# A change to a kernel

A Trainium2 kernel in Tile for eight cores. Each change is traced through the code before it is run; then its result is given, and at the end why.

## The inputs

From the reference program:

~~~python
D_MODEL = 1024
BATCH = 1
SEQ = 1024
DEPTH = 2
CHUNK = 64
N_META = 16
N_PAD = CHUNK - N_META
N_MIXERS = 2
RMS_EPS = 1e-6
L2_EPS = 1e-6
GDN_QK_HEADS = 8
GDN_V_HEADS = 16
GDN_HEAD_DIM = 128
GDN_CONV = 4
GDN_KEY_DIM = GDN_QK_HEADS * GDN_HEAD_DIM
GDN_VAL_DIM = GDN_V_HEADS * GDN_HEAD_DIM
GDN_QKV_DIM = 2 * GDN_KEY_DIM + GDN_VAL_DIM
GDN_IN = GDN_QKV_DIM + GDN_VAL_DIM + 2 * GDN_V_HEADS
ML_HEADS = 4
ML_QK_DIM = 128
ML_V_DIM = 256
ML_GATE_CAP = 15.0
ML_QK_TOT = ML_HEADS * ML_QK_DIM
ML_V_TOT = ML_HEADS * ML_V_DIM
ML_IN = 2 * ML_QK_TOT + 2 * ML_V_TOT + 2 * ML_HEADS
FFN_DIM = 2816
FFN_CONV = 3
N_GDN_LAYERS = (DEPTH + 1) // 2
N_ML_LAYERS = DEPTH // 2
kernel_name = "hybrid_gdn_mlstm_convffn_trunk"
_drawn_inputs = setup_float32
def setup_float32(seed: int = 0) -> dict:
    key = jax.random.key(0)
    ks = jax.random.split(key, 20)
    f32 = jnp.float32
    nrm = lambda k, shape, s: jax.random.normal(k, shape, f32) * s
    x = nrm(ks[0], (BATCH, SEQ, D_MODEL), 1.0)
    meta_tokens = nrm(ks[1], (N_META, D_MODEL), 1.0)
    norm_w = 1.0 + nrm(ks[2], (DEPTH, 4, D_MODEL), 0.05)
    gdn_w_in = nrm(ks[3], (N_GDN_LAYERS, D_MODEL, GDN_IN), D_MODEL ** -0.5)
    gdn_conv_w = nrm(ks[4], (N_GDN_LAYERS, GDN_CONV, GDN_QKV_DIM), GDN_CONV ** -0.5)
    gdn_a_log = jnp.log(jax.random.uniform(ks[5], (N_GDN_LAYERS, GDN_V_HEADS), f32, 1.0, 16.0))
    dt = jnp.exp(jax.random.uniform(ks[6], (N_GDN_LAYERS, GDN_V_HEADS), f32, np.log(1e-3), np.log(1e-1)))
    gdn_dt_bias = dt + jnp.log(-jnp.expm1(-dt))
    gdn_norm_w = 1.0 + nrm(ks[7], (N_GDN_LAYERS, GDN_HEAD_DIM), 0.05)
    gdn_w_out = nrm(ks[8], (N_GDN_LAYERS, GDN_VAL_DIM, D_MODEL), GDN_VAL_DIM ** -0.5)
    ml_w_in = nrm(ks[9], (N_ML_LAYERS, D_MODEL, ML_IN), D_MODEL ** -0.5)
    ig_b = nrm(ks[10], (N_ML_LAYERS, ML_HEADS), 0.1)
    fg_b = jnp.linspace(3.0, 6.0, ML_HEADS, dtype=f32)[None] + nrm(ks[11], (N_ML_LAYERS, ML_HEADS), 0.1)
    ml_gate_b = jnp.concatenate([ig_b, fg_b], -1)
    ml_norm_w = 1.0 + nrm(ks[12], (N_ML_LAYERS, ML_V_TOT), 0.05)
    ml_w_out = nrm(ks[13], (N_ML_LAYERS, ML_V_TOT, D_MODEL), ML_V_TOT ** -0.5)
    ffn_w_up = nrm(ks[14], (DEPTH, D_MODEL, 2 * FFN_DIM), D_MODEL ** -0.5)
    ffn_conv_w = nrm(ks[15], (DEPTH, FFN_CONV, 2 * FFN_DIM), FFN_CONV ** -0.5)
    ffn_conv_b = nrm(ks[16], (DEPTH, 2 * FFN_DIM), 0.01)
    ffn_w_down = nrm(ks[17], (DEPTH, FFN_DIM, D_MODEL), FFN_DIM ** -0.5)
    return {"x": x, "meta_tokens": meta_tokens, "norm_w": norm_w,
            "gdn_w_in": gdn_w_in, "gdn_conv_w": gdn_conv_w, "gdn_a_log": gdn_a_log,
            "gdn_dt_bias": gdn_dt_bias, "gdn_norm_w": gdn_norm_w, "gdn_w_out": gdn_w_out,
            "ml_w_in": ml_w_in, "ml_gate_b": ml_gate_b, "ml_norm_w": ml_norm_w, "ml_w_out": ml_w_out,
            "ffn_w_up": ffn_w_up, "ffn_conv_w": ffn_conv_w, "ffn_conv_b": ffn_conv_b, "ffn_w_down": ffn_w_down}
def setup_float32(seed=0):
    import zlib
    import numpy as np
    out = dict(_drawn_inputs(seed))
    spreads = {}
    factors = {'ffn_conv_b': 4.202}
    for name, (base, spread) in spreads.items():
        noise = np.random.default_rng([zlib.crc32(name.encode()), seed]).standard_normal(out[name].shape)
        drawn = base * np.exp(spread * noise) if base else spread * noise
        out[name] = __import__('jax').numpy.asarray(drawn.astype(out[name].dtype))
    for name, factor in factors.items():
        out[name] = (out[name] * factor).astype(out[name].dtype)
    return out
def setup_inputs():
    return {k: jnp.asarray(v).astype(jnp.bfloat16) for k, v in setup_float32(0).items()}
~~~

## The kernel

This version passes the check below. Parts that the changes do not touch are left out, as marked.

~~~python
import math
import concourse.bass as bass
from concourse import mybir
F32 = mybir.dt.float32
BF = mybir.dt.bfloat16
AF = mybir.ActivationFunctionType
OP = mybir.AluOpType
D = 1024
NM = 16
EPS = 1e-6
HALF = 512
FF = 352
def input_shard_spec():
    return {}
def kernel(tc, ins, outs):
    nc = tc.nc
    out = outs[0]
    G = [list(range(8))]
    pid = nc.partition_id()
    V, S, P, T, Q = nc.vector, nc.scalar, nc.gpsimd, nc.tensor, nc.sync
    from contextlib import ExitStack
    es = ExitStack()
    cst = es.enter_context(tc.sbuf_pool(name="cst", bufs=1))
    wp = es.enter_context(tc.sbuf_pool(name="wp", bufs=1))
    res = es.enter_context(tc.sbuf_pool(name="res", bufs=1))
    psm = es.enter_context(tc.psum_pool(name="psm", bufs=1))
    pin_ins = [None]
    last_silu = [None]
    last_lnexp = [None]
    def nosync(a, b):
        tc.add_manual_dep(a.ins, b.ins.name, mybir.DependencyInfo(mybir.DependencyClass.NoSync, mybir.DependencyReason.DATA), reason="act table order")
    def pin():
        i = S.preload_act_table_set("natural_log_exp_and_others")
        if last_silu[0] is not None:
            nosync(i, last_silu[0])
        pin_ins[0] = i
    def act(o, i, f, **kw):
        r = S.activation(o, i, f, **kw)
        if f == AF.Silu:
            if last_lnexp[0] is not None:
                nosync(r, last_lnexp[0])
            last_silu[0] = r
        elif f in (AF.Ln, AF.Exp):
            if pin_ins[0] is not None:
                nosync(r, pin_ins[0])
            last_lnexp[0] = r
        return r
    def mm_ps(dt=F32, n=512):
        return psm.tile([128, n], dt, name="mm", tag="mm", bufs=5)
    def sm_ps():
        return psm.tile([128, 512], F32, name="sm", tag="sm", bufs=1)
    def acc_ps(i):
        return psm.tile([128, 512], F32, name=f"acc{i}", tag=f"acc{i}", bufs=1)
    x2 = ins["x"][0]
    xpool = ExitStack()
    xp = xpool.enter_context(tc.sbuf_pool(name="xp", bufs=1, side="right"))
    xt = []
    for t in range(8):
        a = xp.tile([128, D], BF, name=f"xt{t}", tag="xt", bufs=4)
        Q.dma_start(out=a[:], in_=x2[128 * t:128 * (t + 1), :])
        xt.append(a)
        if t == 0:
            xm = xp.tile([16, D], BF, name="xm")
            Q.dma_start(out=xm[:], in_=ins["meta_tokens"][:, :])
            nwr = xp.tile([64, 128], BF, name="nwr")
            Q.dma_start(out=nwr[:], in_=ins["norm_w"].rearrange("i n (k p) -> (i n k) p", p=128))
    win = xp.tile([128, 8, 772], BF, name="win")
    gw = ins["gdn_w_in"][0]
    def wsl(ap2, c0, n):
        return ap2[:, bass.ds(c0, n)].rearrange("(k p) c -> p k c", p=128)
    Q.dma_start(out=win[:, :, 0:128], in_=wsl(gw, pid * 128, 128))
    Q.dma_start(out=win[:, :, 128:256], in_=wsl(gw, pid * 128 + 1024, 128))
    gall = xp.tile([128, 8, 32], BF, name="gall")
    Q.dma_start(out=gall[:], in_=gw[:, 6144:6176].rearrange("(k p) c -> p k c", p=128))
    cwr = xp.tile([4, 512], BF, name="cwr")
    cw = ins["gdn_conv_w"][0]
    Q.dma_start(out=cwr[:, 0:128], in_=cw[:, bass.ds(pid * 128, 128)])
    Q.dma_start(out=cwr[:, 128:256], in_=cw[:, bass.ds(pid * 128 + 1024, 128)])
    Q.dma_start(out=cwr[:, 256:512], in_=cw[:, bass.ds(pid * 256 + 2048, 256)])
    alb = xp.tile([128, 16], BF, name="alb")
    dtb = xp.tile([128, 16], BF, name="dtb")
    Q.dma_start(out=alb[:], in_=ins["gdn_a_log"][0].partition_broadcast(128))
    Q.dma_start(out=dtb[:], in_=ins["gdn_dt_bias"][0].partition_broadcast(128))
    Q.dma_start(out=win[:, :, 256:512], in_=wsl(gw, pid * 256 + 2048, 256))
    Q.dma_start(out=win[:, :, 512:768], in_=wsl(gw, pid * 256 + 4096, 256))
    gnr = xp.tile([2, 128], BF, name="gnr")
    Q.dma_start(out=gnr[0:1, :], in_=ins["gdn_norm_w"][0:1, :])
    Q.dma_start(out=gnr[1:2, :], in_=ins["ml_norm_w"][0:1, bass.ds(pid * 128, 128)])
    xo = xp.tile([128, D], BF, name="xo")
    Q.dma_start(out=xo[0:64, :], in_=x2[bass.ds(pid * 64, 64), :])
    Q.dma_start(out=xo[64:128, :], in_=x2[bass.ds(pid * 64 + 512, 64), :])
    mo = xp.tile([2, D], BF, name="mo")
    Q.dma_start(out=mo[:], in_=ins["meta_tokens"][bass.ds(pid * 2, 2), :])
    fr = []
    for i in range(2):
        a = xp.tile([4, 704], BF, name=f"fr{i}")
        for u in range(2):
            Q.dma_start(out=a[0:3, u * FF:(u + 1) * FF], in_=ins["ffn_conv_w"][i][:, bass.ds(pid * FF + u * 2816, FF)])
            Q.dma_start(out=a[3:4, u * FF:(u + 1) * FF], in_=ins["ffn_conv_b"][i:i + 1, bass.ds(pid * FF + u * 2816, FF)])
        fr.append(a)
    wout = wp.tile([128, 16, D], BF, name="wout", tag="wout")
    wo = ins["gdn_w_out"][0].rearrange("(k p) d -> p k d", p=128)
    for i in range(4):
        Q.dma_start(out=wout[:, 4 * i:4 * i + 4, :], in_=wo[:, 4 * i:4 * i + 4, :])
    def load_up(i):
        w = wp.tile([128, 8, 704], BF, name=f"wup{i}", tag="wup")
        u = ins["ffn_w_up"][i]
        Q.dma_start(out=w[:, :, 0:FF], in_=wsl(u, pid * FF, FF))
        Q.dma_start(out=w[:, :, FF:704], in_=wsl(u, pid * FF + 2816, FF))
        return w
    JS = [(0, 128), (128, 128), (256, 96)]
    def load_down(i):
        w = wlate.tile([128, 3, 8, D], BF, name=f"wd{i}", tag="wd")
        u = ins["ffn_w_down"][i].rearrange("(s c) d -> c s d", c=FF)
        for j, (c0, n) in enumerate(JS):
            for h in range(2):
                Q.dma_start(out=w[0:n, j, 4 * h:4 * h + 4, :], in_=u[c0:c0 + n, 4 * h:4 * h + 4, :])
        return w
    wup0 = load_up(0)
    mlw = ins["ml_w_in"][0]
    hd = pid // 2
    mall = cst.tile([128, 8, 8], BF, name="mall")
    Q.dma_start(out=mall[:], in_=mlw[:, 3072:3080].rearrange("(k p) c -> p k c", p=128))
    mgb = cst.tile([128, 8], BF, name="mgb")
    Q.dma_start(out=mgb[:], in_=ins["ml_gate_b"][0].partition_broadcast(128))
    pin()
    ident = cst.tile([128, 128], BF, name="ident")
    identf = cst.tile([128, 128], F32, name="identf")
    triU = cst.tile([128, 128], F32, name="triU")
    strL = cst.tile([128, 128], F32, name="strL")
    strLb = cst.tile([128, 128], BF, name="strLb")
    triUb = cst.tile([128, 128], BF, name="triUb")
    blk = cst.tile([128, 4, 32], BF, name="blk")
    lmc = cst.tile([128, 5, 32], BF, name="lmc")
    x2m = cst.tile([128, 32], BF, name="x2m")
    mneg = cst.tile([128, 4, 128], BF, name="mneg")
    mnegf = cst.tile([128, 128], F32, name="mnegf")
    ones = cst.tile([128, 128], BF, name="ones")
    onesf = cst.tile([128, 128], F32, name="onesf")
    vmask = cst.tile([128, 9], F32, name="vmask")
    eps_t = cst.tile([128, 1], F32, name="eps_t")
    qsc_t = cst.tile([128, 1], F32, name="qsc_t")
# ... lines 143 to 145 left out
    V.memset(qsc_t[:], -0.5 * math.log(128.0))
    def sel(ap, pattern, base, cm, op, fill):
        P.affine_select(out=ap, in_=ap, compare_op=op, fill=fill, base=base, pattern=pattern, channel_multiplier=cm)
    for t_ in (ident, identf):
        V.memset(t_[:], 0.0)
# ... lines 151 to 162 left out
    for s in (1, 2, 4, 8, 16, 32, 64):
        m = cst.tile([128, 128], BF, name=f"lm{s}")
# ... lines 165 to 181 left out
    nwc = cst.tile([128, 64], F32, name="nwc")
# ... lines 183 to 185 left out
    colw = cst.tile([128, 18], F32, name="colw")
# ... lines 187 to 193 left out
    for i in range(2):
        c = cst.tile([128, 6, 4], F32, name=f"fcw{i}")
# ... lines 196 to 204 left out
    def nw(i, n, k):
        return nwc[:, (i * 4 + n) * 8 + k:(i * 4 + n) * 8 + k + 1]
    P.tensor_copy(win[:, :, 768:770], gall[:, :, bass.ds(pid * 2, 2)])
    P.tensor_copy(win[:, :, 770:772], gall[:, :, bass.ds(pid * 2 + 16, 2)])
    for k in range(8):
        V.tensor_scalar(out=win[:, k, :], in0=win[:, k, :], scalar1=nw(0, 0, k), scalar2=None, op0=OP.mult)
    gbt = cst.tile([128, 2], F32, name="gbt")
    def prep_ml():
        Q.dma_start(out=mwin[:, :, 0:128], in_=wsl(mlw, hd * 128, 128))
        Q.dma_start(out=mwin[:, :, 128:256], in_=wsl(mlw, hd * 128 + 512, 128))
        Q.dma_start(out=mwin[:, :, 256:384], in_=wsl(mlw, pid * 128 + 1024, 128))
        Q.dma_start(out=mwin[:, :, 384:512], in_=wsl(mlw, pid * 128 + 2048, 128))
        P.tensor_copy(wmg[:, :, 0:1], mall[:, :, bass.ds(hd, 1)])
        P.tensor_copy(wmg[:, :, 1:2], mall[:, :, bass.ds(hd + 4, 1)])
        P.tensor_copy(gbt[:, 0:1], mgb[:, bass.ds(hd, 1)])
        P.tensor_copy(gbt[:, 1:2], mgb[:, bass.ds(hd + 4, 1)])
        for k in range(8):
            V.tensor_scalar(out=mwin[:, k, :], in0=mwin[:, k, :], scalar1=nw(1, 0, k), scalar2=None, op0=OP.mult)
            V.tensor_scalar(out=wmg[:, k, :], in0=wmg[:, k, :], scalar1=nw(1, 0, k), scalar2=None, op0=OP.mult)
    def fold_up(w, i):
        for k in range(8):
            V.tensor_scalar(out=w[:, k, :], in0=w[:, k, :], scalar1=nw(i, 2, k), scalar2=None, op0=OP.mult)
    def rsqrt_act(dst, src, n_mean, bias2=0.0, tmp=None):
        p = src.shape[0]
        tmp = src if tmp is None else tmp
        act(tmp, src, AF.Ln, bias=eps_t[0:p, :], scale=1.0 / n_mean)
        act(dst, tmp, AF.Exp, bias=bias2, scale=-0.5)
    gp = ExitStack()
    g1 = gp.enter_context(tc.sbuf_pool(name="g1", bufs=1))
    hT = xp.tile([128, 8, 1040], BF, name="hT")
    ssx = cst.tile([128, 9], F32, name="ssx")
    rsx = cst.tile([128, 9], F32, name="rsx")
    V.memset(ssx[:], 1.0)
    tlist = [(xm, 16, 0)] + [(xt[t], 128, t + 1) for t in range(8)]
    for grp in ([0, 1, 2], [3, 4], [5, 6], [7, 8]):
        for ti in grp:
            a, p, c = tlist[ti]
            junk = xp.tile([128, D], BF, name="junk", tag="junk", bufs=1)
# ... lines 243 to 248 left out
        for ti in grp:
            a, p, c = tlist[ti]
            xn = xp.tile([128, D], BF, name="xn", tag="xn", bufs=2)
            V.tensor_scalar(out=xn[0:p, :], in0=a[0:p, :], scalar1=rsx[0:p, c:c + 1], scalar2=None, op0=OP.mult)
            ps = mm_ps(BF, 1024)
            pv = ps[:].rearrange("p (k t) -> p k t", k=8)
# ... lines 255 to 261 left out
    NA, NB = 66, 64
    hsA = res.tile([128, 8, NA], F32, name="hsA")
    hsB = res.tile([128, 8, NB], F32, name="hsB")
    def load_res():
        for kk in range(1):
            ps = mm_ps(BF, 1024)
            pv = ps[:].rearrange("p (k t) -> p k t", k=8)
            for k in range(8):
                T.transpose(pv[:, k, :], xo[:, 128 * k:128 * k + 128], ident[:])
            V.tensor_copy(hsA[:, :, 0:64], pv[:, :, 0:64])
            V.tensor_copy(hsB[:], pv[:, :, 64:128])
            ps = mm_ps(BF, 1024)
            pv = ps[:, 0:16].rearrange("p (k t) -> p k t", k=8)
            for k in range(8):
                T.transpose(pv[:, k, :], mo[:, 128 * k:128 * k + 128], ident[0:2, 0:2])
            V.tensor_copy(hsA[:, :, 64:66], pv[:, :, :])
    GRP = [(0, 16), (16, 512), (528, 512)]
    def proj_mm(ps, c0, M, col, n):
        for k in range(8):
            T.matmul(ps[0:M, 0:n], win[:, k, c0:c0 + M], hT[:, k, col:col + n], start=(k == 0), stop=(k == 7))
    dg = xp.tile([128, 16, 128], BF, name="dg")
    for i in range(16):
        V.tensor_scalar(out=dg[:, i, :], in0=ident[:], scalar1=colw[:, i:i + 1], scalar2=None, op0=OP.mult)
    kq = g1.tile([128, 9, 2, 128], BF, name="kq")
    vT = g1.tile([128, 9, 2, 128], BF, name="vT")
    V.memset(kq[:, 0, :, :], 0.0)
    V.memset(vT[:, 0, :, :], 0.0)
    zs = g1.tile([128, 2, 1040], BF, name="zs")
    raws = []
    for ct in range(4):
        raws.append(None)
    def grid(t, sl, gi):
        if gi == 0:
            return t[:, 0, sl, 0:16]
        return t[:, 1 + 4 * (gi - 1):5 + 4 * (gi - 1), sl, :]
    sil = xp.tile([128, 2, 1040], BF, name="sil")
    for ct in (1, 0, 2, 3):
        raws[ct] = xp.tile([128, 1043], BF, name="raw", tag="raw", bufs=2)
# ... lines 300 to 322 left out
    gsb = g1.tile([128, 9, 4], F32, name="gsb")
# ... lines 324 to 327 left out
    for ct in (1, 0):
        for gi, (c0, n) in enumerate(GRP):
            sq = g1.tile([128, 512], BF, name="sq", tag="sq", bufs=2)
# ... lines 331 to 333 left out
            rb = g1.tile([128, 512], BF, name="rb", tag="rb", bufs=2)
# ... lines 335 to 341 left out
    beta = g1.tile([128, 9, 2], F32, name="beta")
    nbeta = g1.tile([128, 9, 2], F32, name="nbeta")
    gcol = g1.tile([128, 9, 2], F32, name="gcol")
    gt1 = g1.tile([128, 9, 2], F32, name="gt1")
    gt2 = g1.tile([128, 9, 2], F32, name="gt2")
    alv = g1.tile([128, 2], F32, name="alv")
    dtv = g1.tile([128, 2], F32, name="dtv")
# ... lines 349 to 351 left out
    act(gt1[:], gsb[:, :, 0:2], AF.Exp, scale=-1.0)
    V.tensor_scalar(out=gt1[:], in0=gt1[:], scalar1=1.0, scalar2=None, op0=OP.add)
    V.reciprocal(beta[:], gt1[:])
    V.tensor_scalar(out=nbeta[:], in0=beta[:], scalar1=-1.0, scalar2=None, op0=OP.mult)
    bc9 = lambda a: a[:].unsqueeze(1).to_broadcast([128, 9, 2])
    V.tensor_tensor(out=gt1[:], in0=gsb[:, :, 2:4], in1=bc9(dtv), op=OP.add)
    act(gt2[:], gt1[:], AF.Abs)
    act(gt2[:], gt2[:], AF.Exp, scale=-1.0)
    act(gt2[:], gt2[:], AF.Ln, bias=1.0)
    V.tensor_scalar(out=gt1[:], in0=gt1[:], scalar1=0.0, scalar2=None, op0=OP.max)
    V.tensor_add(gt1[:], gt1[:], gt2[:])
    V.tensor_tensor(out=gt1[:], in0=gt1[:], in1=bc9(alv), op=OP.mult)
    V.scalar_tensor_tensor(out=gcol[:], in0=gt1[:], scalar=-1.0, in1=vmask[:].unsqueeze(2).to_broadcast([128, 9, 2]), op0=OP.mult, op1=OP.mult)
# ... lines 365 to 368 left out
    ghl = g1.tile([128, 2, 18], F32, name="ghl")
    ghb = g1.tile([128, 18], BF, name="ghb")
# ... lines 371 to 373 left out
    eg = g1.tile([128, 36], F32, name="eg")
    act(eg[:], ps[:, 0:36], AF.Exp)
    bexp = g1.tile([128, 18], F32, name="bexp")
    V.tensor_mul(bexp[:], beta[:].rearrange("p c h -> p (c h)"), eg[:, 0:18])
    betaf = beta[:].rearrange("p c h -> p (c h)")
    nbf = nbeta[:].rearrange("p c h -> p (c h)")
    for h in range(2):
        for gi, (c0, n) in enumerate(GRP):
            ps = mm_ps()
            proj_mm(ps, 512 + 128 * h, 128, c0, n)
            S.copy(zs[:, h, c0:c0 + n], ps[:, 0:n])
    load_res()
    xpool.close()
    rA = res.tile([128, 8, 2, NA], BF, name="rA")
    rB = res.tile([128, 8, 2, NB], BF, name="rB")
    oA = [res.tile([128, 8, NA], BF, name=f"oA{h}") for h in range(2)]
    oB = [res.tile([128, 8, NB], BF, name=f"oB{h}") for h in range(2)]
    oraw = g1.tile([128, 2, 1040], BF, name="oraw")
    St = [None]
    def a2a(dst, src):
        with tc.collective(replica_groups=G, shared_outs=[d for d in dst], sems=len(dst)) as cc:
            incs = []
            for i, (d, s) in enumerate(zip(dst, src)):
                incs.append(cc.remote_dma_broadcast_einops(d, s, remote_sem=cc.sems[i], rearrange="R p S f -> S p R f"))
            for i, d in enumerate(dst):
                cc.wait_inc(cc.sems[i], incs[i], acquire=[d])
    def bc(ap, shape):
        return ap.to_broadcast(shape)
    def chunk_prep(cs, g2):
        n_c = len(cs)
        nm = 2 * n_c
        m0 = 2 * cs[0]
        W = nm * 128
        kta = g2.tile([128, 4, 256], BF, name="kta", tag="kta", bufs=4)
        uw = g2.tile([128, 4, 256], BF, name="uw", tag="uw", bufs=4)
        PcT = g2.tile([128, 4, 128], BF, name="PcT", tag="PcT", bufs=4)
        qe = g2.tile([128, 4, 128], BF, name="qe", tag="qe", bufs=4)
        gtri = g2.tile([128, 2, 4, 128], BF, name="gtri", tag="gtri", bufs=3)
        for i, c in enumerate(cs):
            CH[c] = (kta, uw, PcT, qe, 2 * i)
        for i in range(nm):
            for e in range(2):
                V.tensor_scalar(out=gtri[:, e, i, :], in0=triUb[:], scalar1=ghl[:, e, m0 + i:m0 + i + 1], scalar2=None, op0=OP.mult)
        gtf = [gtri[:, e].rearrange("p m t -> p (m t)")[:, 0:W] for e in range(2)]
        ps = mm_ps()
        T.matmul(ps[:, 0:W], strLb[:], gtf[0], start=True, stop=False)
        T.matmul(ps[:, 0:W], strLb[:], gtf[1], start=False, stop=False)
        T.matmul(ps[:, 0:W], ident[:], mneg[:].rearrange("p m t -> p (m t)")[:, 0:W], start=False, stop=True)
        decT = g2.tile([128, 4, 128], BF, name="decT", tag="decT", bufs=3)
        dTf = decT[:].rearrange("p m t -> p (m t)")
        act(dTf[:, 0:W], ps[:, 0:W], AF.Exp)
        yield
        ps = mm_ps()
        T.matmul(ps[:, 0:W], ones[:], gtf[0], start=True, stop=False)
        T.matmul(ps[:, 0:W], ones[:], gtf[1], start=False, stop=True)
        eGb = g2.tile([128, 4, 128], BF, name="eGb", tag="eGb", bufs=3)
        gt = g2.tile([128, 4], F32, name="gt", tag="gt", bufs=4)
        act(eGb[:].rearrange("p m t -> p (m t)")[:, 0:W], ps[:, 0:W], AF.Exp)
        act(gt[:, 0:nm], ps[:, 0:W].rearrange("p (m t) -> p m t", t=128)[:, :, 127], AF.Exp)
        yield
        ps = mm_ps()
        pv = ps[:].rearrange("p (c a t) -> p c a t", c=2, a=2)
        for i, c in enumerate(cs):
            T.matmul(ps[:, 256 * i:256 * i + 256], kq[:, c, 0, :], kq[:, c, :, :].rearrange("p a t -> p (a t)"), start=True, stop=True)
        kks = g2.tile([128, 2, 128], BF, name="kks", tag="kks", bufs=3)
        V.tensor_tensor(out=kks[:, 0:n_c, :], in0=pv[:, 0:n_c, 0, :], in1=bc(strL[:].unsqueeze(1), [128, n_c, 128]), op=OP.mult)
        ktav = kta[:, 0:nm, :].rearrange("p (c h) t -> p c h t", h=2)
        dv4 = decT[:].rearrange("p (c h) t -> p c h t", h=2)[:, 0:n_c]
        V.tensor_tensor(out=ktav[:, :, :, 128:256], in0=bc(pv[:, 0:n_c, 1, :].unsqueeze(2), [128, n_c, 2, 128]), in1=dv4, op=OP.mult)
        yield
        pst = mm_ps(BF, 1024)
        for i in range(nm):
            T.transpose(pst[:, 128 * i:128 * i + 128], decT[:, i, :], ident[:])
        Nn = g2.tile([128, 4, 128], BF, name="Nn", tag="Nn", bufs=3)
        for i in range(nm):
            V.scalar_tensor_tensor(out=Nn[:, i, :], in0=pst[:, 128 * i:128 * i + 128], scalar=nbf[:, m0 + i:m0 + i + 1], in1=kks[:, i // 2, :], op0=OP.mult, op1=OP.mult)
        V.tensor_tensor(out=Nn[:, 0:nm, :], in0=Nn[:, 0:nm, :], in1=bc(ident[:].unsqueeze(1), [128, nm, 128]), op=OP.add)
        yield
        def t4(name, bufs):
            return g2.tile([128, 4, 128], BF, name=name, tag=name, bufs=bufs)
        def tc_(name, bufs):
            return g2.tile([128, 4, 32], BF, name=name, tag=name, bufs=bufs)
        def expand(o, c):
            V.tensor_tensor(out=o[:, 0:nm].rearrange("p m (b t) -> p m b t", b=4), in0=bc(c[:, 0:nm].unsqueeze(2), [128, nm, 4, 32]),
                            in1=bc(blk[:].unsqueeze(1), [128, nm, 4, 32]), op=OP.mult)
        def mv(p, w):
            return p[:, 0:nm * w].rearrange("p (m t) -> p m t", t=w)
        fl_ = lambda t_: t_[:].rearrange("p m t -> p (m t)")
        Nbd = t4("Nbd", 3)
        V.tensor_tensor(out=Nbd[:, 0:nm], in0=Nn[:, 0:nm], in1=bc(blk[:].rearrange("p b t -> p (b t)").unsqueeze(1), [128, nm, 128]), op=OP.mult)
        Xc = tc_("Xc", 6)
        for q in range(4):
            qs = slice(32 * q, 32 * q + 32)
            V.tensor_tensor(out=Xc[qs, 0:nm], in0=Nn[qs, 0:nm, qs], in1=bc(x2m[qs].unsqueeze(1), [32, nm, 32]), op=OP.mult)
        Tc = tc_("Tc", 6)
        V.transpose(fl_(Tc)[:, 0:32 * nm], fl_(Xc)[:, 0:32 * nm])
        Xb = t4("Xb", 6)
        expand(Xb, Xc)
        yield
        pst = mm_ps(BF, 1024)
        for i, c in enumerate(cs):
            T.transpose(pst[:, 128 * i:128 * i + 128], kq[:, c, 0, :], ident[:])
            for h in range(2):
                j = 2 + 2 * i + h
                T.transpose(pst[:, 128 * j:128 * j + 128], vT[:, c, h, :], ident[:])
        rhsb = g2.tile([128, 4, 256], BF, name="rhsb", tag="rhsb", bufs=3)
        for i in range(nm):
            kp = pst[:, 128 * (i // 2):128 * (i // 2) + 128]
            vp = pst[:, 256 + 128 * i:384 + 128 * i]
            S.mul(rhsb[:, i, 128:256], kp, bexp[:, m0 + i:m0 + i + 1])
            S.mul(rhsb[:, i, 0:128], vp, betaf[:, m0 + i:m0 + i + 1])
            S.mul(kta[:, i, 0:128], kp, eg[:, 18 + m0 + i:19 + m0 + i])
        yield
        for li_, s in enumerate((2, 4, 8, 16)):
            ps = mm_ps()
            for i in range(nm):
                T.matmul(ps[:, 32 * i:32 * i + 32], Nbd[:, i, :], Tc[:, i, :], start=True, stop=True)
            Yc = tc_("Yc", 3)
            V.tensor_tensor(out=Yc[:, 0:nm], in0=mv(ps, 32), in1=bc(lmc[:, li_ + 1, :].unsqueeze(1), [128, nm, 32]), op=OP.mult)
            ps = mm_ps()
            for i in range(nm):
                T.matmul(ps[:, 32 * i:32 * i + 32], Xb[:, i, :], Yc[:, i, :], start=True, stop=True)
            Tc = tc_("Tc", 6)
            S.copy(fl_(Tc)[:, 0:32 * nm], ps[:, 0:32 * nm])
            Xc = tc_("Xc", 6)
            V.transpose(fl_(Xc)[:, 0:32 * nm], fl_(Tc)[:, 0:32 * nm])
            Xb = t4("Xb", 6)
            expand(Xb, Xc)
            yield
        qd = g2.tile([128, 4, 128], BF, name="qd", tag="qd", bufs=3)
        for i, c in enumerate(cs):
            V.tensor_tensor(out=qd[:, 2 * i:2 * i + 2, :], in0=bc(kq[:, c, 1, :].unsqueeze(1), [128, 2, 128]), in1=eGb[:, 2 * i:2 * i + 2, :], op=OP.mult)
        Tb = t4("Tb", 6)
        expand(Tb, Tc)
        for s in (32, 64):
            ps = mm_ps()
            for i in range(nm):
                T.matmul(ps[:, 128 * i:128 * i + 128], Nn[:, i, :], Tb[:, i, :], start=True, stop=True)
            Y = t4("Y", 3)
            V.tensor_tensor(out=Y[:, 0:nm], in0=mv(ps, 128), in1=bc(lmask[s][:].unsqueeze(1), [128, nm, 128]), op=OP.mult)
            yield
            ps2 = mm_ps()
            for i in range(nm):
                T.matmul(ps2[:, 128 * i:128 * i + 128], Xb[:, i, :], Y[:, i, :], start=True, stop=True)
            Tb = t4("Tb", 6)
            S.copy(fl_(Tb)[:, 0:W], ps2[:, 0:W])
            if s == 32:
                ps3 = mm_ps()
                for i in range(nm):
                    T.matmul(ps3[:, 128 * i:128 * i + 128], Y[:, i, :], Xb[:, i, :], start=True, stop=True)
                Xb = t4("Xb", 6)
                S.copy(fl_(Xb)[:, 0:W], ps3[:, 0:W])
            yield
        Tm = Tb
        for i, c in enumerate(cs):
            ps = mm_ps()
            for h in range(2):
                T.matmul(ps[:, 256 * h:256 * h + 256], Tm[:, 2 * i + h, :], rhsb[:, 2 * i + h, :], start=True, stop=True)
            m = 2 * i
            S.copy(uw[:, m:m + 2, :].rearrange("p m t -> p (m t)"), ps[:])
            ps = mm_ps()
            for h in range(2):
                T.matmul(ps[:, 256 * h:256 * h + 256], uw[:, m + h, 128:256], kta[:, m + h, :], start=True, stop=True)
            pv = ps[:].rearrange("p (h t) -> p h t", h=2)
            for h in range(2):
                V.scalar_tensor_tensor(out=PcT[:, m + h, :], in0=ident[:], scalar=gt[:, 2 * i + h:2 * i + h + 1], in1=pv[:, h, 0:128], op0=OP.mult, op1=OP.subtract)
            V.tensor_tensor(out=qe[:, m:m + 2, :], in0=qd[:, 2 * i:2 * i + 2, :], in1=pv[:, :, 128:256], op=OP.subtract)
            yield
    CH = {}
    def scan(cs):
        for c in cs:
            kta, uw, PcT, qe, m = CH[c]
            if c < 8:
                ps = acc_ps(0)
                for h in range(2):
                    sl = slice(128 * h, 128 * h + 128)
                    if c > 0:
                        T.matmul(ps[:, sl], PcT[:, m + h, :], St[c][:, h, :], start=True, stop=False)
                    T.matmul(ps[:, sl], kta[:, m + h, 0:128], uw[:, m + h, 0:128], start=(c == 0), stop=True)
                Sn = g1.tile([128, 2, 128], BF, name="Sn", tag="Sn", bufs=3)
                S.copy(Sn[:].rearrange("p h t -> p (h t)"), ps[:, 0:256])
                St.append(Sn)
            w = 16 if c == 0 else 128
            ps = acc_ps(1)
            for h in range(2):
                o = ps[:, w * h:w * h + w]
                if c > 0:
                    T.matmul(o, St[c][:, h, :], qe[:, m + h, :], start=True, stop=False)
                T.matmul(o, uw[:, m + h, 0:128], kta[:, m + h, 128:128 + w], start=(c == 0), stop=True)
            k0 = 0 if c == 0 else 16 + 128 * (c - 1)
            S.copy(oraw[:, :, k0:k0 + w], ps[:, 0:2 * w].rearrange("p (h t) -> p h t", h=2))
            yield
    def run(gens):
        gens = list(gens)
        while gens:
            for g in list(gens):
                if next(g, StopIteration) is StopIteration:
                    gens.remove(g)
    def o_norm(h, col, n):
        src = oraw[:, h, col:col + n]
        sq = g1.tile([128, 512], BF, name="sq", tag="sq", bufs=2)
# ... lines 575 to 578 left out
        e = g1.tile([128, 512], F32, name="ze", tag="ze", bufs=1)
        act(e[:, 0:n], z, AF.Exp, scale=-1.0)
        V.tensor_scalar(out=e[:, 0:n], in0=e[:, 0:n], scalar1=1e18, scalar2=None, op0=OP.min)
        act(e[:, 0:n], e[:, 0:n], AF.Ln, bias=1.0)
        act(p2[:, 0:n], p2[:, 0:n], AF.Ln, bias=eps_t[:], scale=1.0 / 128.0)
        V.scalar_tensor_tensor(out=e[:, 0:n], in0=p2[:, 0:n], scalar=0.5, in1=e[:, 0:n], op0=OP.mult, op1=OP.add)
        rb = g1.tile([128, 512], BF, name="rb", tag="rb", bufs=2)
        act(rb[:, 0:n], e[:, 0:n], AF.Exp, scale=-1.0)
        ob = g1.tile([128, 512], BF, name="ob", tag="ob", bufs=2)
        V.scalar_tensor_tensor(out=ob[:, 0:n], in0=src, scalar=gnw, in1=rb[:, 0:n], op0=OP.mult, op1=OP.mult)
        return ob, z
    def gdn_out(half):
        for h in range(2):
            ob, z = o_norm(h, 16 + 512 * half, 512)
            dst = (oA if half == 0 else oB)[h]
            V.tensor_mul(dst[:, :, 0:64], ob[:].rearrange("p (s f) -> p s f", s=8), z.rearrange("p (s f) -> p s f", s=8))
            if half == 0:
                ob, z = o_norm(h, 0, 16)
                V.tensor_mul(dst[:, :, 64:66], ob[:, 0:16].rearrange("p (s f) -> p s f", s=8), z.rearrange("p (s f) -> p s f", s=8))
        r = rA if half == 0 else rB
        a2a([r[:, :, h, :] for h in range(2)], [(oA if half == 0 else oB)[h][:] for h in range(2)])
    fold_up(wup0, 0)
    g2p = ExitStack()
    g2 = g2p.enter_context(tc.sbuf_pool(name="g2", bufs=1, side="right", reuse_waits="tile"))
    run([chunk_prep([0, 1], g2), chunk_prep([2, 3], g2), chunk_prep([4], g2)])
    run([scan(range(5)), chunk_prep([5, 6], g2), chunk_prep([7, 8], g2)])
    gdn_out(0)
    run([scan(range(5, 9))])
    gdn_out(1)
    g2p.close()
    wlp = ExitStack()
    wlate = wlp.enter_context(tc.sbuf_pool(name="wlate", bufs=1, side="right", reuse_waits="tile"))
    wd0 = load_down(0)
    hgA = wlate.tile([128, 8, 8, NA], BF, name="hgA")
    hgB = wlate.tile([128, 8, 8, NB], BF, name="hgB")
    HS = [hsA, hsB]
    NT = [NA, NB]
    HG = [hgA, hgB]
    hn = [res.tile([128, 8, NT[i]], BF, name=f"hn{i}") for i in range(2)]
    def sumsq(src, n, tag):
        sq = res.tile([128, 8, NA], BF, name="sqr", tag="sqr", bufs=2)
        if isinstance(src, list):
            for i, s in enumerate(src):
                act(sq[:, 4 * i:4 * i + 4, 0:n], s, AF.Square)
# ... lines 623 to 627 left out
        r = res.tile([128, NA], F32, name="rsv", tag="rsv", bufs=4)
        rsqrt_act(r[:, 0:n], p[:, 0:n], D)
        return r
    def mix_tail(half, accs, li, ni, last=False):
# ... lines 632 to 634 left out
        tmp = res.tile([128, 8, NA], F32, name="mtmp", tag="mtmp", bufs=1)
# ... lines 636 to 642 left out
        V.tensor_tensor(out=hn[half][:], in0=hs[:], in1=bc(r2[:, 0:n].unsqueeze(1), [128, 8, n]), op=OP.mult)
# ... lines 644 to 647 left out
    def hview(half, k):
        return HG[half][:, :, k, 0:64]
    def hmeta(k):
        return hgA[:, :, k, 64:66]
    for half in range(2):
# ... lines 653 to 655 left out
        for dt in range(8):
            o = accs[dt // 4][:, (dt % 4) * n:(dt % 4) * n + n]
            for kt in range(16):
                T.matmul(o, wout[:, kt, 128 * dt:128 * dt + 128], r[:, kt // 2, kt % 2, :], start=(kt == 0), stop=(kt == 15))
        mix_tail(half, accs, 0, 1)
    gp.close()
    def ffn(li, wup, wd, last):
        fs = ExitStack()
        f1 = fs.enter_context(tc.sbuf_pool(name=f"f{li}", bufs=1))
        us = []
        for t in range(6):
            u = f1.tile([128, 1042], BF, name=f"u{t}")
            V.memset(u[:, 0:2], 0.0)
            us.append(u)
        actv = [[f1.tile([128, 8, NT[half]], BF, name=f"act{half}{j}") for j in range(3)] for half in range(2)]
        ra = [[f1.tile([128, 8, NT[half]], BF, name=f"ra{half}{j}") for j in range(3)] for half in range(2)]
        cw = fcw[li]
        for half in range(2):
            for j, (c0, M) in enumerate(JS):
                for u in range(2):
                    t = 3 * u + j
                    cs = u * FF + c0
                    ps = mm_ps()
                    for k in range(8):
                        T.matmul(ps[0:M, :], wup[:, k, cs:cs + M], hview(half, k), start=(k == 0), stop=(k == 7))
                    S.copy(us[t][0:M, 18 + 512 * half:530 + 512 * half], ps[0:M, :])
                    if half == 0:
                        ps = mm_ps()
                        for k in range(8):
                            T.matmul(ps[0:M, 0:16], wup[:, k, cs:cs + M], hmeta(k), start=(k == 0), stop=(k == 7))
                        S.copy(us[t][0:M, 2:18], ps[0:M, 0:16])
                lo, n = (0, 528) if half == 0 else (528, 512)
                cv = []
                for u in range(2):
                    t = 3 * u + j
                    w = lambda a: cw[0:M, t, a:a + 1]
                    us_ = us[t]
                    c1 = f1.tile([128, 528], F32, name="c1", tag="c1", bufs=2)
                    c2 = f1.tile([128, 528], F32, name="c2", tag="c2", bufs=2)
                    c3 = f1.tile([128, 528], BF, name="c3", tag="c3", bufs=4)
                    V.tensor_scalar(out=c1[0:M, 0:n], in0=us_[0:M, lo:lo + n], scalar1=w(0), scalar2=w(3), op0=OP.mult, op1=OP.add)
                    V.scalar_tensor_tensor(out=c2[0:M, 0:n], in0=us_[0:M, lo + 1:lo + 1 + n], scalar=w(1), in1=c1[0:M, 0:n], op0=OP.mult, op1=OP.add)
                    V.scalar_tensor_tensor(out=c3[0:M, 0:n], in0=us_[0:M, lo + 2:lo + 2 + n], scalar=w(2), in1=c2[0:M, 0:n], op0=OP.mult, op1=OP.add)
                    cv.append(c3)
                sg = f1.tile([128, 528], BF, name="sg", tag="sg", bufs=2)
                act(sg[0:M, 0:n], cv[0][0:M, 0:n], AF.Silu)
                a = actv[half][j]
                x0 = 16 if half == 0 else 0
                V.tensor_mul(a[0:M, :, 0:64], sg[0:M, x0:x0 + 512].rearrange("p (s f) -> p s f", s=8), cv[1][0:M, x0:x0 + 512].rearrange("p (s f) -> p s f", s=8))
                if half == 0:
                    V.tensor_mul(a[0:M, :, 64:66], sg[0:M, 0:16].rearrange("p (s f) -> p s f", s=8), cv[1][0:M, 0:16].rearrange("p (s f) -> p s f", s=8))
                a2a([ra[half][j][0:M]], [a[0:M]])
        pin()
        for half in range(2):
            n = NT[half]
            accs = [acc_ps(0), acc_ps(1)]
            for dt in range(8):
                o = accs[dt // 4][:, (dt % 4) * n:(dt % 4) * n + n]
                i = 0
                for j, (c0, M) in enumerate(JS):
                    for s in range(8):
                        T.matmul(o, wd[0:M, j, s, 128 * dt:128 * dt + 128], ra[half][j][0:M, s, :], start=(i == 0), stop=(i == 23))
                        i += 1
            mix_tail(half, accs, li, 3, last)
        fs.close()
    mwp = ExitStack()
    mwpool = mwp.enter_context(tc.sbuf_pool(name="mwp", bufs=1))
    mwin = mwpool.tile([128, 8, 512], BF, name="mwin")
    wmg = mwpool.tile([128, 8, 2], BF, name="wmg")
    prep_ml()
    ffn(0, wup0, wd0, False)
    wup1 = load_up(1)
    fold_up(wup1, 1)
    wd1 = load_down(1)
    mwo = wp.tile([128, 8, D], BF, name="mwo", tag="wout")
    Q.dma_start(out=mwo[:], in_=ins["ml_w_out"][0].rearrange("(k p) d -> p k d", p=128))
    ms = ExitStack()
    m1 = ms.enter_context(tc.sbuf_pool(name="m1", bufs=1))
    lrow = m1.tile([1, 2, 1040], F32, name="lrow")
    lg = m1.tile([128, 10, 2], F32, name="lg")
    V.memset(lg[:], 0.0)
    ps = sm_ps()
    pv = ps[:, 0:18].rearrange("p (c g) -> p c g", g=2)
    mc = m1.tile([128, 8, 16], BF, name="mc")
    V.tensor_copy(mc[:].rearrange("p k (r t) -> p r k t", t=2), hgA[:, :, :, 64:66])
    for k in range(8):
        T.matmul(pv[0:16, 0, :], mc[:, k, :], wmg[:, k, :], start=(k == 0), stop=(k == 7))
    V.tensor_copy(lg[0:16, 0, :], pv[0:16, 0, :])
    li, lf = lrow[:, 0, :], lrow[:, 1, :]
    bb = m1.tile([1, 1040], F32, name="bb")[:]
    mm_ = m1.tile([1, 1040], F32, name="mrow")[:]
    zr = m1.tile([1, 1], F32, name="zr")
    V.memset(zr[:], 0.0)
    Rb = m1.tile([128, 1040], F32, name="Rb")
    fl = m1.tile([128, 1040], F32, name="fl")
    Rd = m1.tile([128, 8, 128], F32, name="Rd")
    Rd0 = m1.tile([16, 16], F32, name="Rd0")
    cjc = m1.tile([128, 9], F32, name="cjc")
    ld = m1.tile([128, 10, 2], F32, name="ld")
    pad = m1.tile([1, 1], F32, name="pad")
    def ml_gates(half):
# ... lines 757 to 768 left out
        for a0, a1 in segs:
            x = lg[:, a0:a1, :]
            V.tensor_tensor(out=x, in0=x, in1=gbt[:].unsqueeze(1).to_broadcast([128, a1 - a0, 2]), op=OP.add)
            V.tensor_scalar(out=x, in0=x, scalar1=300.0, scalar2=None, op0=OP.min)
            d = ld[:, a0:a1, :]
            act(d, x, AF.Exp, scale=2.0 / 15.0)
            V.tensor_scalar(out=d, in0=d, scalar1=1.0, scalar2=None, op0=OP.add)
            V.reciprocal(d, d)
            V.tensor_scalar(out=x, in0=d, scalar1=-30.0, scalar2=15.0, op0=OP.mult, op1=OP.add)
            act(d, x, AF.Exp, scale=-1.0)
            act(d, d, AF.Ln, bias=1.0)
            V.tensor_scalar(out=x[:, :, 1], in0=d[:, :, 1], scalar1=-1.0, scalar2=None, op0=OP.mult)
        if half == 0:
            V.scalar_tensor_tensor(out=pad[:], in0=lg[0:1, 9, 1:2], scalar=48.0, in1=lg[0:1, 9, 0:1], op0=OP.mult, op1=OP.max)
# ... lines 783 to 794 left out
        V.tensor_tensor_scan(out=mm_[:, sl], data0=lf[:, sl], data1=li[:, sl], initial=(pad[:] if half == 0 else mm_[:, lo - 1:lo]), op0=OP.add, op1=OP.max)
        V.tensor_tensor_scan(out=bb[:, sl], data0=lf[:, sl], data1=zr[:].to_broadcast([1, n]), initial=(0.0 if half == 0 else bb[:, lo - 1:lo]), op0=OP.add, op1=OP.add)
# ... lines 797 to 813 left out
        V.tensor_tensor(out=Rd[:, 4 * half:4 * half + 4, :], in0=Rb[:, 16 + 512 * half:528 + 512 * half].rearrange("p (c t) -> p c t", c=4), in1=bc(mnegf[:].unsqueeze(1), [128, 4, 128]), op=OP.add)
    for half in range(2):
        ml_gates(half)
    qk = m1.tile([128, 2, 1040], BF, name="qk")
    og = m1.tile([128, 1040], BF, name="og")
    vt = m1.tile([128, 9, 128], BF, name="vt")
    vch = m1.tile([128, 1040], BF, name="vch")
    for ct in (0, 1, 2, 3):
        for gi, (c0, n) in enumerate(GRP):
            ps = mm_ps()
            for k in range(8):
                rhs = hmeta(k) if gi == 0 else hview(gi - 1, k)
                T.matmul(ps[:, 0:n], mwin[:, k, 128 * ct:128 * ct + 128], rhs, start=(k == 0), stop=(k == 7))
            if ct == 0:
                V.tensor_scalar(out=qk[:, 0, c0:c0 + n], in0=ps[:, 0:n], scalar1=128.0 ** -0.5, scalar2=None, op0=OP.mult)
            elif ct == 1:
                V.tensor_copy(qk[:, 1, c0:c0 + n], ps[:, 0:n])
            elif ct == 2:
                V.tensor_copy(vch[:, c0:c0 + n], ps[:, 0:n])
            else:
                e = m1.tile([128, 512], F32, name="oe", tag="oe", bufs=1)
                V.tensor_scalar(out=e[:, 0:n], in0=ps[:, 0:n], scalar1=-40.0, scalar2=None, op0=OP.max)
                act(e[:, 0:n], e[:, 0:n], AF.Exp, scale=-1.0)
                act(e[:, 0:n], e[:, 0:n], AF.Ln, bias=1.0)
                act(og[:, c0:c0 + n], e[:, 0:n], AF.Exp, scale=-1.0)
                V.tensor_scalar(out=og[:, c0:c0 + n], in0=og[:, c0:c0 + n], scalar1=mnw, scalar2=None, op0=OP.mult)
    for grp in ((0, 1, 2, 3, 4), (5, 6, 7, 8)):
        ps = mm_ps(BF, 1024)
# ... lines 842 to 845 left out
    mh = [m1.tile([128, 8, NT[i]], BF, name=f"mh{i}") for i in range(2)]
    mg = [m1.tile([128, 8, NT[i]], BF, name=f"mg{i}") for i in range(2)]
    rh = [m1.tile([128, 8, NT[i]], BF, name=f"rh{i}") for i in range(2)]
    rg = [m1.tile([128, 8, NT[i]], BF, name=f"rg{i}") for i in range(2)]
    def attend(units, n, q0, num, den):
        for ui, (j, st, dia) in enumerate(units):
# ... lines 852 to 856 left out
            E = m1.tile([128, 512], BF, name="E", tag="E", bufs=3)
            d = 0
            if dia is not None:
                d = dia.shape[-1]
                act(E[0:p, 0:d], dia, AF.Exp, bias=cjc[0:p, j:j + 1])
            if w > d:
                act(E[0:p, d:w], Rb[0:p, q0 + st + d:q0 + n], AF.Exp, bias=cjc[0:p, j:j + 1])
            wD = m1.tile([128, 512], BF, name="wD", tag="wD", bufs=3)
# ... lines 865 to 868 left out
    def finish_h(n, q0, num, den, dst):
        dab = m1.tile([128, 512], F32, name="dab", tag="dab", bufs=1)
        act(dab[:, 0:n], den[:, 0:n], AF.Abs)
        V.tensor_tensor(out=dab[:, 0:n], in0=dab[:, 0:n], in1=fl[:, q0:q0 + n], op=OP.max)
        act(dab[:, 0:n], dab[:, 0:n], AF.Ln)
        act(dab[:, 0:n], dab[:, 0:n], AF.Exp, scale=-1.0)
        V.tensor_tensor(out=dst, in0=num[:, 0:n].rearrange("p (s f) -> p s f", s=8), in1=dab[:, 0:n].rearrange("p (s f) -> p s f", s=8), op=OP.mult)
    for half in range(2):
        q0 = 16 + 512 * half
        num, den = acc_ps(0), acc_ps(1)
        units = [(0, 0, None)]
        for j in range(1, 5 + 4 * half):
            if j <= 4 * half:
                units.append((j, 0, None))
            else:
                units.append((j, 128 * (j - 1 - 4 * half), Rd[:, j - 1, :]))
# ... lines 885 to 893 left out
    for half in range(2):
        n = NT[half]
        sq = res.tile([128, 8, NA], BF, name="sqr", tag="sqr", bufs=2)
# ... lines 897 to 901 left out
        rs = m1.tile([128, 4, NA], F32, name="rs4", tag="rs4", bufs=2)
        rsf = rs[:].rearrange("p h t -> p (h t)")[:, 0:4 * n]
        rsqrt_act(rsf, p[:, 0:4 * n], 256.0, tmp=rsf)
        xg = m1.tile([128, 8, NA], BF, name="xg", tag="xg", bufs=2)
        V.tensor_mul(xg[:, :, 0:n], rh[half][:], rg[half][:])
        xr = m1.tile([128, 8, NA], BF, name="xr", tag="xr", bufs=2)
        V.tensor_tensor(out=xr[:, :, 0:n].rearrange("p (h e) t -> p h e t", e=2), in0=xg[:, :, 0:n].rearrange("p (h e) t -> p h e t", e=2),
                        in1=bc(rsf.rearrange("p (h t) -> p h t", h=4).unsqueeze(2), [128, 4, 2, n]), op=OP.mult)
        accs = [acc_ps(0), acc_ps(1)]
        for dt in range(8):
            o = accs[dt // 4][:, (dt % 4) * n:(dt % 4) * n + n]
            for kt in range(8):
                T.matmul(o, mwo[:, kt, 128 * dt:128 * dt + 128], xr[:, kt, 0:n], start=(kt == 0), stop=(kt == 7))
        mix_tail(half, accs, 1, 1)
    ms.close()
    mwp.close()
    ffn(1, wup1, wd1, True)
    fps = ExitStack()
    finp = fps.enter_context(tc.sbuf_pool(name="finp", bufs=1))
    fgt = [finp.tile([64, 8, D], BF, name=f"fg{half}") for half in range(2)]
    for half in range(2):
        fin = finp.tile([64, D], BF, name=f"fin{half}")
        for kk in range(2):
            ps = mm_ps()
            for k in range(4):
                T.transpose(ps[0:64, 128 * k:128 * k + 128], HS[half][:, 4 * kk + k, 0:64], identf[:])
            S.copy(fin[:, 512 * kk:512 * kk + 512], ps[0:64, :])
        fg = fgt[half]
        with tc.collective(replica_groups=G, shared_outs=[fg[:]], sems=1) as cc:
            inc = cc.remote_dma_broadcast_einops(fg[:], fin[:], remote_sem=cc.sems[0], repeat="R p f -> S p R f")
            cc.wait_inc(cc.sems[0], inc, acquire=[fg[:]])
        Q.dma_start(out=out[0, 512 * half:512 * half + 512, :].rearrange("(r p) d -> p r d", p=64), in_=fg[:])
    fps.close()
    wlp.close()
    es.close()
~~~

## The check

Each version is built for the chip and then run in the instruction-level simulator with its race detector on. The run must end, and the outputs must be finite and agree with the reference within bounds. A version can fail by a data race, a semaphore race, a deadlock, NaN or inf, wrong values, a read of memory that it has not written, or a refusal by the build. The simulator fills memory that was never written with NaN and refuses most reads of bytes that still belong to an earlier tile. Tile gives a tile its slot at its first write; tiles of one tag take their slots in the order in which the code first writes them, while other ready work may be reordered; a deadlock over slots is found when the kernel is built.

## Change 1, to the kernel above

~~~diff
--- before.py
+++ after.py
@@ -102,18 +102,23 @@
     wo = ins["gdn_w_out"][0].rearrange("(k p) d -> p k d", p=128)
     for i in range(4):
         Q.dma_start(out=wout[:, 4 * i:4 * i + 4, :], in_=wo[:, 4 * i:4 * i + 4, :])
-    def load_up(i):
+    def load_up(i, gt_=None):
         w = wp.tile([128, 8, 704], BF, name=f"wup{i}", tag="wup")
         u = ins["ffn_w_up"][i]
+        if gt_:
+            gt_(w[0:1, 7, 0:2])
+            gt_(w[0:1, 7, 702:704])
         Q.dma_start(out=w[:, :, 0:FF], in_=wsl(u, pid * FF, FF))
         Q.dma_start(out=w[:, :, FF:704], in_=wsl(u, pid * FF + 2816, FF))
         return w
     JS = [(0, 128), (128, 128), (256, 96)]
-    def load_down(i):
-        w = wlate.tile([128, 3, 8, D], BF, name=f"wd{i}", tag="wd")
+    def load_down(i, gt_=None):
+        w = wdpool.tile([128, 3, 8, D], BF, name=f"wd{i}", tag="wd")
         u = ins["ffn_w_down"][i].rearrange("(s c) d -> c s d", c=FF)
         for j, (c0, n) in enumerate(JS):
             for h in range(2):
+                if gt_:
+                    gt_(w[0:1, j, 4 * h, 0:2])
                 Q.dma_start(out=w[0:n, j, 4 * h:4 * h + 4, :], in_=u[c0:c0 + n, 4 * h:4 * h + 4, :])
         return w
     wup0 = load_up(0)
@@ -384,6 +389,9 @@
             S.copy(zs[:, h, c0:c0 + n], ps[:, 0:n])
     load_res()
     xpool.close()
+    wdp = ExitStack()
+    wdpool = wdp.enter_context(tc.sbuf_pool(name="wdp", bufs=1, side="right", reuse_waits="tile"))
+    wd0 = load_down(0)
     rA = res.tile([128, 8, 2, NA], BF, name="rA")
     rB = res.tile([128, 8, 2, NB], BF, name="rB")
     oA = [res.tile([128, 8, NA], BF, name=f"oA{h}") for h in range(2)]
@@ -408,7 +416,9 @@
         uw = g2.tile([128, 4, 256], BF, name="uw", tag="uw", bufs=4)
         PcT = g2.tile([128, 4, 128], BF, name="PcT", tag="PcT", bufs=4)
         qe = g2.tile([128, 4, 128], BF, name="qe", tag="qe", bufs=4)
-        gtri = g2.tile([128, 2, 4, 128], BF, name="gtri", tag="gtri", bufs=3)
+        eGb = qd = qe
+        rhsb = uw
+        gtri = g2.tile([128, 2, 4, 128], BF, name="gtri", tag="gtri", bufs=2)
         for i, c in enumerate(cs):
             CH[c] = (kta, uw, PcT, qe, 2 * i)
         for i in range(nm):
@@ -422,11 +432,9 @@
         decT = g2.tile([128, 4, 128], BF, name="decT", tag="decT", bufs=3)
         dTf = decT[:].rearrange("p m t -> p (m t)")
         act(dTf[:, 0:W], ps[:, 0:W], AF.Exp)
-        yield
         ps = mm_ps()
         T.matmul(ps[:, 0:W], ones[:], gtf[0], start=True, stop=False)
         T.matmul(ps[:, 0:W], ones[:], gtf[1], start=False, stop=True)
-        eGb = g2.tile([128, 4, 128], BF, name="eGb", tag="eGb", bufs=3)
         gt = g2.tile([128, 4], F32, name="gt", tag="gt", bufs=4)
         act(eGb[:].rearrange("p m t -> p (m t)")[:, 0:W], ps[:, 0:W], AF.Exp)
         act(gt[:, 0:nm], ps[:, 0:W].rearrange("p (m t) -> p m t", t=128)[:, :, 127], AF.Exp)
@@ -467,7 +475,7 @@
             V.tensor_tensor(out=Xc[qs, 0:nm], in0=Nn[qs, 0:nm, qs], in1=bc(x2m[qs].unsqueeze(1), [32, nm, 32]), op=OP.mult)
         Tc = tc_("Tc", 6)
         V.transpose(fl_(Tc)[:, 0:32 * nm], fl_(Xc)[:, 0:32 * nm])
-        Xb = t4("Xb", 6)
+        Xb = t4("Xb", 5)
         expand(Xb, Xc)
         yield
         pst = mm_ps(BF, 1024)
@@ -476,7 +484,6 @@
             for h in range(2):
                 j = 2 + 2 * i + h
                 T.transpose(pst[:, 128 * j:128 * j + 128], vT[:, c, h, :], ident[:])
-        rhsb = g2.tile([128, 4, 256], BF, name="rhsb", tag="rhsb", bufs=3)
         for i in range(nm):
             kp = pst[:, 128 * (i // 2):128 * (i // 2) + 128]
             vp = pst[:, 256 + 128 * i:384 + 128 * i]
@@ -497,13 +504,12 @@
             S.copy(fl_(Tc)[:, 0:32 * nm], ps[:, 0:32 * nm])
             Xc = tc_("Xc", 6)
             V.transpose(fl_(Xc)[:, 0:32 * nm], fl_(Tc)[:, 0:32 * nm])
-            Xb = t4("Xb", 6)
+            Xb = t4("Xb", 5)
             expand(Xb, Xc)
             yield
-        qd = g2.tile([128, 4, 128], BF, name="qd", tag="qd", bufs=3)
         for i, c in enumerate(cs):
             V.tensor_tensor(out=qd[:, 2 * i:2 * i + 2, :], in0=bc(kq[:, c, 1, :].unsqueeze(1), [128, 2, 128]), in1=eGb[:, 2 * i:2 * i + 2, :], op=OP.mult)
-        Tb = t4("Tb", 6)
+        Tb = t4("Tb", 4)
         expand(Tb, Tc)
         for s in (32, 64):
             ps = mm_ps()
@@ -515,13 +521,13 @@
             ps2 = mm_ps()
             for i in range(nm):
                 T.matmul(ps2[:, 128 * i:128 * i + 128], Xb[:, i, :], Y[:, i, :], start=True, stop=True)
-            Tb = t4("Tb", 6)
+            Tb = t4("Tb", 4)
             S.copy(fl_(Tb)[:, 0:W], ps2[:, 0:W])
             if s == 32:
                 ps3 = mm_ps()
                 for i in range(nm):
                     T.matmul(ps3[:, 128 * i:128 * i + 128], Y[:, i, :], Xb[:, i, :], start=True, stop=True)
-                Xb = t4("Xb", 6)
+                Xb = t4("Xb", 5)
                 S.copy(fl_(Xb)[:, 0:W], ps3[:, 0:W])
             yield
         Tm = Tb
@@ -599,7 +605,7 @@
         a2a([r[:, :, h, :] for h in range(2)], [(oA if half == 0 else oB)[h][:] for h in range(2)])
     fold_up(wup0, 0)
     g2p = ExitStack()
-    g2 = g2p.enter_context(tc.sbuf_pool(name="g2", bufs=1, side="right", reuse_waits="tile"))
+    g2 = g2p.enter_context(tc.sbuf_pool(name="g2", bufs=1))
     run([chunk_prep([0, 1], g2), chunk_prep([2, 3], g2), chunk_prep([4], g2)])
     run([scan(range(5)), chunk_prep([5, 6], g2), chunk_prep([7, 8], g2)])
     gdn_out(0)
@@ -608,7 +614,6 @@
     g2p.close()
     wlp = ExitStack()
     wlate = wlp.enter_context(tc.sbuf_pool(name="wlate", bufs=1, side="right", reuse_waits="tile"))
-    wd0 = load_down(0)
     hgA = wlate.tile([128, 8, 8, NA], BF, name="hgA")
     hgB = wlate.tile([128, 8, 8, NB], BF, name="hgB")
     HS = [hsA, hsB]
@@ -722,13 +727,18 @@
     mwpool = mwp.enter_context(tc.sbuf_pool(name="mwp", bufs=1))
     mwin = mwpool.tile([128, 8, 512], BF, name="mwin")
     wmg = mwpool.tile([128, 8, 2], BF, name="wmg")
+    def gate(ap):
+        V.tensor_copy(ap, hgB[0:1, 7, 7, 62:64])
+    gate(mwin[0:1, 7, 510:512])
     prep_ml()
+    mwo = wp.tile([128, 8, D], BF, name="mwo", tag="wout")
+    for i in range(2):
+        gate(mwo[0:1, 4 * i + 3, D - 2:D])
+        Q.dma_start(out=mwo[:, 4 * i:4 * i + 4, :], in_=ins["ml_w_out"][0].rearrange("(k p) d -> p k d", p=128)[:, 4 * i:4 * i + 4, :])
     ffn(0, wup0, wd0, False)
-    wup1 = load_up(1)
+    wup1 = load_up(1, gate)
+    wd1 = load_down(1, gate)
     fold_up(wup1, 1)
-    wd1 = load_down(1)
-    mwo = wp.tile([128, 8, D], BF, name="mwo", tag="wout")
-    Q.dma_start(out=mwo[:], in_=ins["ml_w_out"][0].rearrange("(k p) d -> p k d", p=128))
     ms = ExitStack()
     m1 = ms.enter_context(tc.sbuf_pool(name="m1", bufs=1))
     lrow = m1.tile([1, 2, 1040], F32, name="lrow")
@@ -933,4 +943,5 @@
         Q.dma_start(out=out[0, 512 * half:512 * half + 512, :].rearrange("(r p) d -> p r d", p=64), in_=fg[:])
     fps.close()
     wlp.close()
+    wdp.close()
     es.close()
~~~

### Trace

1. The diff in order.
 - `load_up` and `load_down` gain an optional `gt_`, which writes two elements of the new tile before its DMAs. `wd` moves from `wlate` to `wdpool`.
 - Pool `wdp` (right side) opens after `xpool.close()`, and `wd0` loads there.
 - In `chunk_prep`, `eGb = qd = qe` and `rhsb = uw`; the three separate tiles go. `gtri` goes 3 to 2 slots, `Xb` 6 to 5, `Tb` 6 to 4. One `yield` is removed.
 - `g2` moves to the left side, without `reuse_waits="tile"`.
 - `gate` copies `hgB[0:1, 7, 7, 62:64]`. It precedes the `mwin`, `mwo`, `wup1` and `wd1` loads, and `mwo` loads before `ffn(0)` in two pieces.
 - `wdp.close()` is added after `wlp.close()`.

2. Does the alias `eGb = qd = qe` destroy data? The exp writes `eGb`; then `qd[:, 2*i:2*i+2]` is made from `eGb[:, 2*i:2*i+2]`; last, `qe[:, m:m+2]` from `qd[:, 2*i:2*i+2]` with `m = 2*i`. Each output covers exactly its own input, bf16 at unit step. For i=0 the elements are 0:2, for i=1 2:4, so no slice is overwritten before its turn. In group `[4]`, W=256 writes elements 0:2 and only those are read. `gt` is taken from `ps`, not from `eGb`. The overlap hazard that the Trainium skill describes in the VectorE page concerns partial overlap in 2-port modes; these are exact and two-tensor operations. Values are unchanged.

3. Does `rhsb = uw` lose right-hand sides? For i=0 the matmuls read `rhsb[:, 0]` and `rhsb[:, 1]` into `ps`, and then `S.copy(uw[:, 0:2, ...], ps[:])` overwrites those two. The copy needs `ps`, so it follows both reads. For i=1 elements 2 and 3 are read, which i=0 did not touch. The next matmul, `uw[:, m + h, 128:256]`, wants the copied result. All 256 columns are filled by two `S.mul` calls before the first read. Closed.

4. Does the earlier first write of `qe` deadlock over four slots? Groups {0,1}, {2,3}, {4}, {5,6} take slots 0 to 3; {7,8} needs slot 0. Round 1 of the second `run` gives scan c=0, prep {5,6} step 1, prep {7,8} step 1. That last step holds the `eGb` exp, the first write of the fifth `qe`. The last reader of group {0,1}'s `qe` is scan c=1, traced in round 2. So the write stands in the code before the old tile's last read: a real inversion.
 Scan c=1 needs `St[1]`, whose copy is in c=0, plus `acc0` and `acc1`, freed by c=0's two copies, which precede the blocked exp. It needs no `mm` slot and no product of group {7,8}. Up to it PE needs only the four `mm` tiles of the two step 1s, out of five, with earlier ones drained by work already placed. Even with ScalarE held at that exp, PE can finish scan c=1 and free slot 0. No cycle: the write waits and then proceeds.

5. Do the fifth `uw` and `kta` invert too? `kta` is first written in step 2 now, so in round 2, where scan c=1 comes ahead of prep {7,8} in `gens`. `uw` is written by `S.mul` some rounds later. Scan c=1 is the last reader of group {0,1}'s copies. Both are in code order.

6. Is `gtri` with two slots short for three generators? Both uses of `gtf` now sit in step 1 since the `yield` went. A's four `gtri` matmuls precede B's step, and C's write needs A's slot, already read. Closed.

7. `Tb` with four slots: the order is A0 B0 C0 A1 B1 C1 A2 B2 C2. B1 reuses A0, whose reader was the s=32 matmul one step back. B2 reuses A1, read by the s=64 first matmul one step back. C2 reuses B1 likewise. In the second run the first new tile reuses C1 and the next C2, both finished. `Xb` with five: tile n takes tile n-5's slot. With three generators even n-3, the same generator's previous tile, has had its last read before the new write. Both close.

8. Space while `g2` and `wd0` coexist. `g2`: `kta` 8192, `uw` 8192, `PcT` 4096, `qe` 4096, `gtri` 4096, `decT` 3072, `gt` 128, `kks` 1536, `Nn` 3072, `Nbd` 3072, `Xc` 1536, `Tc` 1536, `Xb` 5120, `Yc` 768, `Tb` 4096, `Y` 3072: 55680 bytes. `wd` is 49152; `wp` 32768 + 11264 = 44032. `g1` is about 28100, `res` about 18800 and `cst` about 7900 from the printed tiles. That gives about 203600 against 212992 (208 KiB, the usable figure of the Trainium skill's SBUF page). Left-out lines may hold small tiles, but a gap of about 9 KB remains. Later, `wlate` adds 16640 on the right after `g2` closes. No overflow is shown.

9. Is pool nesting legal? Left: `cst`, `wp`, `res`, `g1`, `g2`, and `g2p.close()` precedes `gp.close()`. Right: `xp` closes, `wdp` opens, `wlate` opens, and they close in reverse. `wd0` reuses bytes of `xp`; its DMAs wait for those readers. Their inputs were issued earlier on the sync queue, so nothing waits on a later DMA.

10. Are the gate writes covered and legal? The copy is SBUF to SBUF on VectorE, one partition, two bf16. `mwin[..., 510:512]` lies inside the 384:512 DMA; `w[0:1, 7, 0:2]` and `702:704` inside the two up DMAs; `w[0:1, j, 4*h, 0:2]` inside each down DMA (n is 96 or 128); `mwo[0:1, 4*i+3, D-2:D]` inside piece i. Each is overwritten by a DMA that Tile orders after it. Three of the four `mwin` DMAs are not covered by the gate, which affects only timing.

11. Is `hgB` written when read? The gates follow both first `mix_tail` calls; the left-out part of `mix_tail` must fill `HG`, as `hview(1, 7)` in `ffn(0)` reads this same element. Later overwriting is a write after a read of a tracked tile.

12. Slot waits of the gated tiles: `mwo` needs `wout` free, whose last reads are in the layer-0 output loop before it. `wup1` and `wd1` follow `ffn(0)`, the last user of `wup0` and `wd0`. `fold_up(wup1, 1)` now follows the `wd1` gates on VectorE; those wait on `ffn(0)` alone. No cycle.

13. Weighing: no fault was followed to a failure. The riskiest access is the fifth `qe` first write through `act(eGb[...])`, closed by scan c=1 depending only on c=0's `S.copy` calls and `acc_ps` banks. Some risk remains in space in left-out lines. The forecast is a pass.

Verdict before the run: it passes the check (chance of passing: 82 in 100).

### Result

The version passed the check.

## Why change 1 passed

A near version deadlocked:

~~~text
concourse.bass_interp.DeadlockException: Deadlock detected!
Tile ze_2029 (needed by I-2030, InstActivation from kernel.py::38) is waiting for a slot of tag 'ze' (without tag= or offset=, a tile's tag is its name) of pool 'g1' (bufs=1); all of that tag's slots are held by ze_2014.
Tile gtri_1031 (needed by I-1032, InstTensorScalarPtr from kernel.py::426) is waiting for a slot of tag 'gtri' (without tag= or offset=, a tile's tag is its name) of pool 'g2' (bufs=2); all of that tag's slots are held by gtri_1012, gtri_993.
If the tiles on a line above must be live at the same time, raise bufs= for their tag or give some of them another tag.
[cut]
~~~

From that version to this one:

~~~diff
--- before.py
+++ after.py
@@ -433,5 +433,4 @@
         dTf = decT[:].rearrange("p m t -> p (m t)")
         act(dTf[:, 0:W], ps[:, 0:W], AF.Exp)
-        yield
         ps = mm_ps()
         T.matmul(ps[:, 0:W], ones[:], gtf[0], start=True, stop=False)
~~~

The tightest place is `gtri`, cut to `bufs=2` while the first `run` interleaves three `chunk_prep` generators. All four matmuls reading `gtf`, two with `strLb` and two with `ones`, now stand before the generator's first `yield`. Group {0,1}'s `gtri` is therefore read out in the code before group {4} first writes its own, and so the third tile gets a slot.

The near version kept a `yield` between the two matmul pairs. Groups {0,1}, {2,3} and {4} then each wrote `gtri` before group {0,1}'s `ones` matmuls. The message shows this: `gtri_1031` waits while `gtri_1012` and `gtri_993` hold both slots. The deciding rule is the settled one of Tile: tiles of one tag are first written in code order. The likely closing link is tag `mm`: group {0,1}'s `ones` matmul writes an `mm` tile that comes after group {4}'s first `mm` tile, and that one's matmul needs the blocked `gtri`. The `ze_2029` line is likely a consequence, since `ze` belongs to the later `o_norm`.

The kernel before change 1 had the same `yield`, but `bufs=3` gave each of the three generators a slot. The early first write of the fifth `qe` is safe because scan c=1, its old tile's last reader, uses `acc_ps` banks and no `mm` tile.

On a chip. No chip run of this version is shown, and a pass in the simulator leaves that open.

The trace in hindsight. The forecast was right. Step 6 decided it: the removed `yield` puts "A's four `gtri` matmuls" before the next generator's step. It did not work out what the `yield` would have caused; the near version's message shows that. Step 13 ranked the `qe` write as riskiest, and the pass settles that it does not deadlock.

False in step 8: "`res` about 18800". With slots padded to 32 bytes the printed tiles give 19936 bytes, so the total is about 204800 instead of "about 203600", and the gap is about 8100 bytes instead of "about 9 KB". The conclusion stands, and the pass settles that the space suffices.

Step 11 rested on the left-out part of `mix_tail`, and step 8 allowed for left-out tiles. The pass supports both.

To carry over. When `bufs=` falls below the number of interleaved generators, check that each tile's last read stands before the `yield` at which the next generator first writes that tag, and check whether that read needs a later tile of another shared tag.
